# A change to a kernel

A Trainium2 kernel in raw Bass. Each change is traced through the code before it is run; then its result is given, and at the end why.

## The inputs

From the reference program:

~~~python
D_MODEL = 1024
BATCH = 1
SEQ = 512
DEPTH = 1
DEC_BATCH = 8
DEC_SEQ = 4
PAST_LEN = 256
PAGE_SIZE = 128
HEAD_DIM = 64
N_HEADS_FOX = 8
N_HEADS_DIL = 8
W_FOX = N_HEADS_FOX * HEAD_DIM
W_DIL = N_HEADS_DIL * HEAD_DIM
D_MIX = W_FOX + W_DIL
N_IN = 3 * W_FOX + 3 * W_DIL + N_HEADS_FOX
DIL_CONFIGS = ((128, 1), (512, 4), (2048, 16))
MAX_WINDOW = 2048
Q_BLOCK = 128
N_BUCKETS = 32
MAX_DISTANCE = 2048
N_KEYS = 128
N_EXPERTS = N_KEYS * N_KEYS
PEER_HEADS = 8
PEER_TOPK = 16
D_QUERY = 256
PEER_BLOCK = 256
RMS_EPS = 1e-6
FORGET_BIAS_INIT = 3.0
kernel_name = "hymba_fox_dilated_peer_step"
_drawn_inputs = setup_inputs
def setup_inputs(seed: int = 0) -> dict:
    key = jax.random.key(seed)
    ks = jax.random.split(key, 24)
    f32 = jnp.float32
    n_pages = PAST_LEN // PAGE_SIZE
    n_used = DEC_BATCH * n_pages
    n_pool = n_used + max(1, n_used // 4)
    win_buf = min(MAX_WINDOW, PAST_LEN)
    def nrm(k, shape, scale):
        return jax.random.normal(k, shape, f32) * scale
    return {
        "x_prompt": nrm(ks[0], (BATCH, SEQ, D_MODEL), 1.0),
        "x_sample": nrm(ks[1], (DEC_BATCH, DEC_SEQ, D_MODEL), 1.0),
        "cache_k_fox": nrm(ks[2], (DEPTH, n_pool, PAGE_SIZE, N_HEADS_FOX, HEAD_DIM), 1.0),
        "cache_v_fox": nrm(ks[3], (DEPTH, n_pool, PAGE_SIZE, N_HEADS_FOX, HEAD_DIM), 1.0),
        "cache_logf_fox": jax.nn.log_sigmoid(FORGET_BIAS_INIT + nrm(ks[4], (DEPTH, n_pool, PAGE_SIZE, N_HEADS_FOX), 1.0)),
        "cache_k_win": nrm(ks[5], (DEPTH, DEC_BATCH, win_buf, N_HEADS_DIL, HEAD_DIM), 1.0),
        "cache_v_win": nrm(ks[6], (DEPTH, DEC_BATCH, win_buf, N_HEADS_DIL, HEAD_DIM), 1.0),
        "page_table": jax.random.permutation(ks[7], n_pool)[:n_used].reshape(DEC_BATCH, n_pages).astype(jnp.int32),
        "g_attn": 1.0 + nrm(ks[8], (DEPTH, D_MODEL), 0.02),
        "w_in": nrm(ks[9], (DEPTH, D_MODEL, N_IN), D_MODEL ** -0.5),
        "b_fgate": FORGET_BIAS_INIT + nrm(ks[10], (DEPTH, N_HEADS_FOX), 0.1),
        "g_out_fox": 1.0 + nrm(ks[11], (DEPTH, W_FOX), 0.02),
        "g_out_dil": 1.0 + nrm(ks[12], (DEPTH, W_DIL), 0.02),
        "w_out": nrm(ks[13], (DEPTH, D_MIX, D_MODEL), D_MIX ** -0.5),
        "rel_bias": nrm(ks[14], (N_BUCKETS, N_HEADS_DIL), 0.5),
        "g_ffn": 1.0 + nrm(ks[15], (DEPTH, D_MODEL), 0.02),
        "w_query": nrm(ks[16], (DEPTH, D_MODEL, PEER_HEADS * D_QUERY), D_MODEL ** -0.5),
        "sub_keys": nrm(ks[17], (DEPTH, 2, N_KEYS, D_QUERY // 2), (D_QUERY // 2) ** -0.5),
        "u_experts": nrm(ks[18], (DEPTH, N_EXPERTS, D_MODEL), D_MODEL ** -0.5),
        "v_experts": nrm(ks[19], (DEPTH, N_EXPERTS, D_MODEL), (PEER_HEADS * PEER_TOPK) ** -0.5),
        "g_final": 1.0 + nrm(ks[20], (D_MODEL,), 0.02),
    }
def setup_inputs(seed=0):
    import zlib
    import numpy as np
    out = dict(_drawn_inputs(seed))
    spreads = {}
    factors = {'g_out_fox': 16.925, 'g_out_dil': 17.678, 'g_ffn': 30.288, 'g_final': 8.715}
    for name, (base, spread) in spreads.items():
        noise = np.random.default_rng([zlib.crc32(name.encode()), seed]).standard_normal(out[name].shape)
        drawn = base * np.exp(spread * noise) if base else spread * noise
        out[name] = jnp.asarray(drawn.astype(out[name].dtype))
    for name, factor in factors.items():
        out[name] = (out[name] * factor).astype(out[name].dtype)
    return out
~~~

## The kernel

This version passes the check below. Parts that the changes do not touch are left out, as marked.

~~~python
import math
import numpy as np
import concourse.bass as bass
from concourse import mybir
from contextlib import ExitStack
F32 = mybir.dt.float32
F32R = mybir.dt.float32r
U32 = mybir.dt.uint32
BF16 = mybir.dt.bfloat16
ACT = mybir.ActivationFunctionType
ALU = mybir.AluOpType
AX = mybir.AxisListType
P = 128
D = 1024
KD = D // P
SEQ, DEC_B, DEC_S, PAST = 512, 8, 4, 256
PAGE = 128
NS = DEC_B * DEC_S
NT = SEQ + NS
TT = SEQ // P + 1
NTP = TT * P
HALF = NT // 2
HD, NH = 64, 8
# ... lines 24 to 30 left out
SCALE8 = HD ** 0.5
# ... lines 32 to 35 left out
GT = 4
# ... lines 37 to 39 left out
SR = NSLOT // SG
# ... lines 41 to 43 left out
def build(nc, A, O):
# ... lines 45 to 48 left out
    def sb(stack, name, shape, dt=F32, side="left"):
        return stack.enter_context(nc.sbuf_tensor(name, shape, dt, side=side))
    def ps(stack, name, shape):
        return stack.enter_context(nc.psum_tensor(name, shape, F32))
# ... lines 53 to 58 left out
    with ctx:
# ... lines 60 to 65 left out
        mid_hi = sb(persistent, "mid_hi", [P, KD, NT], F32R)
        mid_lo = sb(persistent, "mid_lo", [P, KD, NT], F32R)
# ... lines 68 to 75 left out
        def late_sem(name):
            late_sems.append(nc.alloc_semaphore(name=name))
            return late_sems[-1]
# ... lines 79 to 81 left out
        def pipelined_norm(sems, source, row_of, slot_tiles, gain, stat, root, rtmp, sq, tp, hi, lo):
# ... lines 83 to 121 left out
            def half_split_lo(dve, n):
# ... lines 123 to 125 left out
                nc.vector.tensor_tensor(lo[:, k0:k0 + 4, t * P:t * P + r], tp[n % 3][:, :, :r],
                                        hi[:, k0:k0 + 4, t * P:t * P + r].bitcast(F32), ALU.subtract).then_inc(split_lo, 1)
# ... lines 128 to 168 left out
        def mm3(out, a_hi, a_lo, b_hi, b_lo, first, last):
            nc.tensor.matmul(out, a_hi, b_hi, start=first, stop=False)
            nc.tensor.matmul(out, a_hi, b_lo, start=False, stop=False)
            return nc.tensor.matmul(out, a_lo, b_hi, start=False, stop=last)
        def token_rows_product(st, tag, xhi, xlo, w, wld, w_dram, widths, evacuate, acc):
# ... lines 174 to 181 left out
            def on_scalar(act, chunks=range(w_tiles)):
                for chunk in chunks:
# ... lines 184 to 187 left out
                    nc.scalar.activation(whi[:, u, :, :n], w[:, u, :, :n], ACT.Copy).then_inc(hi_done, 1)
            def split_lo(dve, chunk):
                dve.wait_ge(hi_done, chunk + 1)
                u, n = chunk % 2, widths[chunk]
                nc.vector.tensor_tensor(wlo[:, u, :, :n], w[:, u, :, :n], whi[:, u, :, :n].bitcast(F32),
                                        ALU.subtract).then_inc(lo_done, 1)
# ... lines 194 to 229 left out
        with ExitStack() as st:
            x_in = sb(st, "x_in", [P, TT, D])
            gain = sb(st, "a_gain", [P, D])
# ... lines 233 to 245 left out
            def _(sp):
# ... lines 247 to 250 left out
                sp.dma_start(gain[:], A["g_attn_row"].broadcast_to([P, D])).then_inc(gain_ld, 16)
# ... lines 252 to 268 left out
            norm = pipelined_norm(n_sems, source, row_of, (0, 1), gain, stat, root, rtmp, sq, tp, xhi, xlo)
            @block.scalar
            def _(act):
# ... lines 272 to 274 left out
                def between(n):
# ... lines 276 to 278 left out
                    if n == 7:
                        act.wait_ge(t_mm, 2)
                        nc.scalar.activation(brow[:, :SEQ], bp[:, :SEQ], ACT.Copy, scale=SCALE8).then_inc(t_ev, 1)
                        nc.scalar.activation(brow[:, SEQ:], bp[:, SEQ:], ACT.Copy, scale=SCALE8).then_inc(t_ev, 1)
# ... lines 283 to 310 left out
        with ExitStack() as st:
# ... lines 312 to 332 left out
            def project_on_scalar(act):
                act.sem_inc(ev_done, 2)
                def split(m, u):
                    act.wait_ge(wld[u], 16 * m + 16)
                    act.wait_ge(mm_done, 2 * m + u + 1)
                    nc.scalar.activation(whi[:, u], w[:, u], ACT.Copy).then_inc(hi_done, 1)
                def turn(m, last):
                    split(m, 1)
                    act.wait_ge(mm_done, 2 * m + 3)
                    nc.scalar.activation(qkT[:, 2 * m, :].rearrange("p (a b) -> p a b", a=2),
                                         zp[0][:, :, :HALF], ACT.Copy).then_inc(ev_done, 1)
# ... lines 344 to 351 left out
                    nc.scalar.activation(kz[:].rearrange("p (a b) -> p a b", a=2),
                                         zp[1][:, :, :HALF], ACT.Copy).then_inc(ev_done, 1)
# ... lines 354 to 369 left out
            def project_on_vector(dve):
# ... lines 371 to 373 left out
                def split(m, u):
                    dve.wait_ge(hi_done, 2 * m + u + 1)
                    nc.vector.tensor_tensor(wlo[:, u], w[:, u], whi[:, u].bitcast(F32), ALU.subtract).then_inc(lo_done, 1)
# ... lines 377 to 386 left out
                for k in range(0, KD, 2):
                    pair = slice(k, k + 2)
                    nc.vector.tensor_tensor(wlo[:, 0, pair], w[:, 0, pair], whi[:, 0, pair].bitcast(F32),
                                            ALU.subtract).then_inc(first_split, 1)
                dve.wait_ge(first_split, KD // 2)
# ... lines 392 to 428 left out
        with ExitStack() as st:
# ... lines 430 to 439 left out
            def values_on_scalar(act):
# ... lines 441 to 443 left out
                nc.scalar.activation(ge[:], ga[:], ACT.Exp, scale=-1.0).then_inc(f_act, 1)
# ... lines 445 to 499 left out
        UC = PAST + NS
# ... lines 501 to 508 left out
        T = sb(paged, "T", [P, 4, UC])
# ... lines 510 to 526 left out
        with ExitStack() as st:
# ... lines 528 to 544 left out
            S = [ps(st, f"S{i}", [P, SEQ]) for i in range(4)]
# ... lines 546 to 559 left out
            def attend_on_gpsimd(pool):
# ... lines 561 to 563 left out
                nc.gpsimd.memset(T[:], NEG).then_inc(sam["clear"], 1)
# ... lines 565 to 577 left out
                for g in range(DEC_B // GB):
                    for bi in range(GB):
                        rws = slice(NS * bi, NS * (bi + 1))
                        past = bass.AP(bias_dram.tensor, NH * DIST + SEQ - 1 - PAST, [[DIST, NH], [-1, DEC_S], [1, PAST]])
                        pool.dma_start(T[rws, 2 + g, :PAST], past).then_inc(sam["dil"], 16)
                        new = bass.AP(bias_dram.tensor, NH * DIST + SEQ - 1, [[DIST, NH], [-1, DEC_S], [1, DEC_S]])
                        c0 = PAST + DEC_S * (GB * g + bi)
                        pool.dma_start(T[rws, 2 + g, c0:c0 + DEC_S], new).then_inc(sam["dil"], 16)
# ... lines 586 to 618 left out
            def attend_on_tensor(pe):
                pe.wait_ge(const_ev, 1)
                def scores(s):
# ... lines 622 to 633 left out
                    if j < FOX:
                        for u in range(2):
                            nc.tensor.matmul(S[s % 2 * 2 + u][:, max(i - 1, 0) * P:n], identr[:], causalr[:, 0 if i else P:],
                                             start=False, stop=True, skip_group_check=True).then_inc(s_mm, 1)
                def turn(s):
# ... lines 639 to 647 left out
                    for u in range(2):
                        for k in range(s % QB + 1):
                            cols = slice(k * P, (k + 1) * P)
                            last = nc.tensor.transpose(TE[u][:, cols], E[:, s % RE, u, cols], ident[:])
# ... lines 652 to 682 left out
            def attend_on_vector(dve):
                nc.vector.memset(ones[:], 1.0).then_inc(ones_set, 1)
                def maxima(s):
                    j, i = s // QB, s % QB
                    n = (i + 1) * P
                    for u in range(2):
# ... lines 689 to 694 left out
                        nc.vector.tensor_tensor_reduce(
                            out=E[:, s % RE, u, :n], in0=S[s % 2 * 2 + u][:, :n], in1=bias, scale=-1.0 / SCALE8, scalar=3.0e38,
# ... lines 697 to 705 left out
                def split_lo(j):
                    dve.wait_ge(o_hi, j + 1)
                    nc.vector.scalar_tensor_tensor(mid_lo[:, j, :SEQ], OT[j % 2][:], gO[:, j:j + 1], mid_hi[:, j, :SEQ].bitcast(F32),
                                                   ALU.mult, ALU.subtract).then_inc(o_lo, 1)
# ... lines 710 to 727 left out
            def attend_on_scalar(act):
                act.wait_ge(const_ld, 16)
                nc.scalar.activation(causalr[:], causal[:], ACT.Copy)
                nc.scalar.activation(identr[:], ident[:], ACT.Copy).then_inc(const_ev, 1)
                def exponentials(s):
                    n = (s % QB + 1) * P
                    for u in range(2):
                        act.wait_ge(max_done, 2 * s + u + 1)
                        nc.scalar.activation(E[:, s % RE, u, :n], E[:, s % RE, u, :n], ACT.Exp, bias=negm[:, s, u:u + 1], scale=-1.0,
                                             accum_out=den[:, s, u:u + 1]).then_inc(e_done, 1)
                def split_hi(j):
# ... lines 739 to 745 left out
                    nc.scalar.activation(mid_hi[:, j, :SEQ], OT[j % 2][:], ACT.Copy, scale=gO[:, j:j + 1]).then_inc(o_hi, 1)
                exponentials(0)
                exponentials(1)
                for s in range(STEPS):
                    for u in range(2):
                        if kept_by_scalar(s, u):
                            out, acc = keep_turned(act, s, u)
                            nc.scalar.activation(out, acc, ACT.Copy).then_inc(kept_a, 1)
# ... lines 754 to 782 left out
                attend_on_vector(dve)
        vw = sb(persistent, "vw", [P, GT, D], side="right")
# ... lines 785 to 790 stand in the diff
            o_s = sb(st, "o_s", [NS, D])
            sq_s = sb(st, "sq_s", [NS, 512])
            full_s = sb(st, "full_s", [P, KD, NS])
            hmask = sb(st, "hmask", [P, NH])
            sel = sb(st, "sel", [P, 2, NS])
            L = sb(st, "sL", [P, 2, UC])
            E = sb(st, "sE", [P, 2, UC])
            ET = sb(st, "sET", [P, 2, NPG + 1, P])
            negm = sb(st, "snegm", [P, 4])
# ... lines 800 to 806 stand in the diff
            s = sam
            stats = TP[1][:, NPG, 0:2 * (TT - 1)]
# ... lines 809 to 817 left out
            def _(sp):
                for u in range(2):
                    sp.dma_start(w_out[:, u], A["w_out"][u]).then_inc(w_out_loaded[u], 16)
# ... lines 821 to 829 left out
            def _(dve):
# ... lines 831 to 842 left out
                for g in range(2):
                    dve.wait_ge(s["scan"], g + 1)
                    nc.vector.tensor_scalar(T[:, g, :PAST], lg[:, g, :PAST], -SCALE8, None, ALU.mult).then_inc(s["T"], 1)
                    for bi in range(GB):
                        rws = slice(NS * bi, NS * (bi + 1))
                        c0 = PAST + DEC_S * (GB * g + bi)
                        nc.vector.scalar_tensor_tensor(T[rws, g, c0:c0 + DEC_S], lg[rws, g, PAST:], -SCALE8, newmask[rws],
                                                       ALU.mult, ALU.add).then_inc(s["T"], 1)
                def logits(i):
                    if i == 0:
                        dve.wait_ge(s["T"], 2 * (GB + 1))
                    if i >= 2:
# ... lines 855 to 861 stand in the diff
                    if i + 1 < 4:
                        logits(i + 1)
                    dve.wait_ge(s["t_mm"], i + 1)
                    if i >= 2:
                        dve.wait_ge(s["pv"], i - 1)
# ... lines 867 to 872 stand in the diff
                        dve.wait_ge(s["os"], i - 1)
                    nc.vector.scalar_tensor_tensor(
# ... lines 875 to 877 left out
                nc.vector.tensor_tensor(full_s[:], turned_o, gO[:].unsqueeze(2).broadcast_to([P, KD, NS]), ALU.mult).then_inc(s["turn"], 1)
                dve.wait_ge(s["turn"], 3)
                nc.vector.tensor_tensor(mid_lo[:, :, SEQ:], full_s[:], mid_hi[:, :, SEQ:].bitcast(F32), ALU.subtract)
            @block.scalar
            def _(act):
                for i in range(4):
                    act.wait_ge(s["l"], i + 1)
                    if i >= 2:
# ... lines 886 to 891 stand in the diff
                act.wait_ge(s["stat"], 3)
                for kind in range(2):
# ... lines 894 to 898 left out
                nc.scalar.activation(mid_hi[:, :, SEQ:], full_s[:], ACT.Copy).then_inc(s["turn"], 1)
            @block.tensor
            def _(pe):
                def scores(i):
# ... lines 903 to 907 left out
                    for c in range(4):
                        nc.tensor.matmul(S[i % 2][:, PAST:], qd[kind][:, c, GB * g:GB * (g + 1), :],
                                         qkT[:, 2 * (kind * 4 + c) + 1, SEQ:], start=c == 0, stop=c == 3)
                    pe.wait_ge((kld, kwin)[kind][g], 16 * GB * (NPG, 1)[kind])
                    for c in range(4):
                        for bi in range(GB):
                            b = GB * g + bi
                            last = nc.tensor.matmul(S[i % 2][NS * bi:NS * (bi + 1), :PAST], qd[kind][:, c, b, :], kc[:, b, c, :],
                                                    start=c == 0, stop=c == 3)
                    last.then_inc(s["s_mm"], 1)
                def select(i):
# ... lines 919 to 924 stand in the diff
                                                start=True, stop=True)
                last.then_inc(s["stat"], 1)
                scores(0)
                for i, (kind, g) in enumerate(units):
# ... lines 929 to 933 left out
                    if i >= 2:
                        pe.wait_ge(s["et"], i - 1)
# ... lines 936 to 941 stand in the diff
                    nc.tensor.matmul(OP[i % 2][:], ET[:, i % 2, NPG], v[:, TT - 1, kind * 512:(kind + 1) * 512],
                                     start=True, stop=False, skip_group_check=True)
# ... lines 944 to 954 left out
                for kind in range(2):
                    pe.wait_ge(s["oev"], kind + 1)
# ... lines 957 to 962 stand in the diff
        nc.all_engine_barrier()
        h = sb(persistent, "h", [P, TT, D], side="right")
        tables = ExitStack()
# ... lines 966 to 975 left out
        query = ExitStack()
        x2hi, x2lo = mid_hi, mid_lo
        UR = 4
        uw = sb(query, "uw", [P, UR, KD, P])
        uhi = sb(query, "uhi", [P, 2, KD, P], F32R)
        ulo = sb(query, "ulo", [P, 2, KD, P], F32R)
        ge = sb(query, "gelu_out", [P, 2, TD])
        iota = sb(query, "iota", [P, P])
        pick = ExitStack()
# ... lines 985 to 988 left out
        early = ExitStack()
        w_q = sb(early, "qw", [P, 2, KD, P])
# ... lines 991 to 993 left out
        q_hi = sb(early, "qwhi", [P, 2, KD, P], F32R)
        q_lo = sb(early, "qwlo", [P, 2, KD, P], F32R)
# ... lines 996 to 1008 stand in the diff
            out_lo = sb(st, "po_wlo", [P, 2, KD, CW], F32R)
            partial = sb(st, "po_partial", [P, 2, CW])
            mroot, mtmp = (sb(st, "m_" + n, [P, TT, 2]) for n in ("root", "tmp"))
# ... lines 1012 to 1024 stand in the diff
            return x2r[:, 0] if t == 0 else x2r[:NS, 1] if t == TT - 1 else scaled[:, t - 1]
        def half_of(n):
            t, k0 = n // 2, n % 2 * 4
            return slice(k0, k0 + 4), slice(t * P, t * P + rows(t)), rows(t)
        def out_on_sync(sp):
            sp.dma_start(h[:, 0:TT - 1, :], A["x_prompt"].rearrange("(t p) d -> p t d", p=P)).then_inc(h_loaded, 16)
# ... lines 1031 to 1037 stand in the diff
            sp.dma_start(keys[:], A["sub_keys"]).then_inc(keys_loaded, 16)
            for r in range(UR):
                sp.dma_start(uw[:, r], A["u_experts"][r]).then_inc(u_load[r], 16)
        def out_on_scalar(act):
# ... lines 1042 to 1054 stand in the diff
            split(2)
            split(3)
            for u in range(2):
                act.wait_ge(w_q_loaded[u], 16)
                nc.scalar.activation(q_hi[:, u], w_q[:, u], ACT.Copy).then_inc(po["q_split"], 1)
            for i in range(2):
                act.wait_ge(u_load[i], 16)
                nc.scalar.activation(uhi[:, i], uw[:, i], ACT.Copy).then_inc(u_hi, 1)
            def front_squares(t):
                r = rows(t)
                act.wait_ge(po["out"], FINAL - TT + t + 1)
# ... lines 1066 to 1070 left out
            def last_squares(t):
                r = rows(t)
                act.wait_ge(po["out"], FINAL + t + 1)
# ... lines 1074 to 1076 left out
                nc.scalar.activation(sq2[:r, :CW], h[:r, t, BEFORE:], ACT.Square, accum_out=stat[:r, t:t + 1]).then_inc(fs["squared"], 1)
# ... lines 1078 to 1081 left out
            def split_hi(n):
                k, cols, r = half_of(n)
                act.wait_ge(fs["turned"], n + 1)
                nc.scalar.activation(x2hi[:, k, cols], tp2[n % 3][:, :, :r], ACT.Copy).then_inc(fs["split_hi"], 1)
            def row(t):
                act.wait_ge(fs["inverted"], group_of(t) + 1)
                act.wait_ge(fs["gained"], FINAL + t + 1)
                nc.scalar.activation(x2_row(t), x2_row(t), ACT.Copy, scale=stat[:, t:t + 1]).then_inc(scaled_by["act"], 1)
# ... lines 1090 to 1109 left out
        def out_on_gpsimd(pool):
            def gained(chunk, t):
                r = rows(t)
                cols = slice(chunk * CW, (chunk + 1) * CW)
                pool.wait_ge(po["out"], chunk * TT + t + 1)
                nc.gpsimd.tensor_tensor(x2_row(t)[:r, cols], h[:r, t, cols], gain2[:r, cols], ALU.mult).then_inc(fs["gained"], 1)
            pool.sem_inc(u_lo, 2)
            pool.wait_ge(po["gain"], 16)
            for chunk in range(CHUNKS - 1):
                for t in range(TT):
                    gained(chunk, t)
                    if chunk == CHUNKS - 2 and 1 <= t <= 2:
                        pool.wait_ge(u_hi, t)
                        nc.gpsimd.tensor_tensor(ulo[:, t - 1], uw[:, t - 1], uhi[:, t - 1].bitcast(F32), ALU.subtract).then_inc(u_lo, 1)
            for t in range(TT):
                gained(CHUNKS - 1, t)
            t = TT - 1
            pool.wait_ge(fs["inverted"], group_of(t) + 1)
            pool.wait_ge(fs["gained"], FINAL + t + 1)
# ... lines 1129 to 1135 stand in the diff
                r = rows(t)
                cols = slice(chunk * CW, (chunk + 1) * CW)
                n = chunk * TT + t
                dve.wait_ge(po["mm"], n + 1)
                nc.vector.scalar_tensor_tensor(partial[:r, n % 2], out_acc[t][:r, 0], mstat[:r, t, 0:1], h[:r, t, cols],
                                               ALU.mult, ALU.add).then_inc(po["half"], 1)
                dve.wait_ge(po["half"], n + 1)
                nc.vector.scalar_tensor_tensor(h[:r, t, cols], out_acc[t][:r, 1], mstat[:r, t, 1:2], partial[:r, n % 2],
                                               ALU.mult, ALU.add).then_inc(po["out"], 1)
# ... lines 1145 to 1153 left out
            def split_lo(n):
                k, cols, r = half_of(n)
                dve.wait_ge(fs["split_hi"], n + 1)
                nc.vector.tensor_tensor(x2lo[:, k, cols], tp2[n % 3][:, :, :r], x2hi[:, k, cols].bitcast(F32), ALU.subtract).then_inc(fs["split_lo"], 1)
# ... lines 1158 to 1167 stand in the diff
            dve.wait_ge(po["m_inv"], 1)
            dve.wait_ge(h_loaded, 32)
            for chunk in range(CHUNKS - 1):
                for t in range(TT):
# ... lines 1172 to 1174 left out
                    if chunk == CHUNKS - 2 and t >= TT - 2:
                        u = t - (TT - 2)
                        dve.wait_ge(po["q_split"], u + 1)
                        nc.vector.tensor_tensor(q_lo[:, u], w_q[:, u], q_hi[:, u].bitcast(F32), ALU.subtract).then_inc(q_rest, 1)
# ... lines 1179 to 1201 left out
            for n in range(6, 2 * TT):
                split_lo(n)
# ... lines 1204 to 1219 stand in the diff
                pe.wait_ge(scaled_by[SCALES[t]], SCALES[:t + 1].count(SCALES[t]))
                for n in (2 * t, 2 * t + 1):
# ... lines 1222 to 1224 left out
                    for k in range(4):
                        d = (n % 2 * 4 + k) * P
# ... lines 1227 to 1233 stand in the diff
            for t in range(1, TT - 1):
                turn(t)
            return lambda: turn(TT - 1)
        hidden = ExitStack()
        hp = [ps(hidden, f"hp{i}", [P, SEQ]) for i in range(2)]
# ... lines 1239 to 1242 left out
        def u_split_hi(act, m, i, r):
            act.wait_ge(u_load[r], (m - r) * (16 // UR) + 16)
            act.wait_ge(h_mm, m + 1)
            nc.scalar.activation(uhi[:, i], uw[:, r], ACT.Copy).then_inc(u_hi, 1)
        def u_split_lo(pool, m, i, r):
            pool.wait_ge(u_hi, m + 1)
            nc.gpsimd.tensor_tensor(ulo[:, i], uw[:, r], uhi[:, i].bitcast(F32), ALU.subtract).then_inc(u_lo, 1)
        def hidden_product(pe, m, i, parts=(0, 1)):
# ... lines 1251 to 1253 left out
            for k in range(parts[0] * KD // 2, (parts[-1] + 1) * KD // 2):
                last = mm3(hp[i][:, :TD], uhi[:, i, k], ulo[:, i, k], x2hi[:, k, P:SEQ], x2lo[:, k, P:SEQ],
                           k == 0, k == KD - 1)
# ... lines 1257 to 1279 left out
        far = ExitStack()
# ... lines 1281 to 1290 left out
        names = ("tr", "trev", "cut", "oh", "dist", "first", "mm", "ev", "x2p", "tab", "dot", "act")
# ... lines 1292 to 1316 left out
        def multiply(dve, to, b, out):
            nc.vector.tensor_tensor_reduce(out=buffers[to], in0=buffers[to], in1=x2p[:, b // SG], scale=1.0, scalar=0.0,
                                           op0=ALU.mult, op1=ALU.add, accum_out=out).then_inc(gs["dot"], 1)
        with ExitStack() as st:
# ... lines 1321 to 1342 left out
            with ExitStack() as scores:
                zp = ps(scores, "qzp", [P, 2, SEQ])
                sp_ = ps(scores, "qsp", [P, 8, NK])
            gate = ExitStack()
            gp = [ps(gate, f"ggp{i}", [P, 4, P]) for i in range(2)]
            x2p = ps(gate, "x2p", [P, 2, D])
            turned_slots = [gp[i % 2][:].rearrange("p a n -> p (a n)")[:, :TD] for i in range(3)]
            wld = w_q_loaded
            names = ("hi", "lo", "mm", "ev", "smm", "sev", "read", "topk", "exin", "ex", "sum", "chain", "clr")
# ... lines 1352 to 1357 stand in the diff
                for g in range(1, SG):
                    sp.dma_start(x2r[NS * g:NS * (g + 1), 1], x2r[:NS, 1]).then_inc(x2r_spread, 16)
                sp.dma_start(slot_sum[:], A["slot_sum"]).then_inc(x2r_spread, 16)
                with sp.Fori(0, NH - 1) as j:
                    for u in range(2):
                        sp.wait_ge(qs["lo"], 2 * j + u + 3)
# ... lines 1364 to 1369 left out
                for g in range(SG):
                    cols = slice(g * SR, (g + 1) * SR)
                    sp.dma_start(spread_idx[NS * g:NS * (g + 1), :, 0], sample_idx[:, cols]).then_inc(table_spread, 16)
# ... lines 1373 to 1375 left out
                for g in range(SG):
                    cols = slice(g * SR, (g + 1) * SR)
                    sp.dma_start(spread_gate[NS * g:NS * (g + 1), :, 0], GG[:NS, TT - 1, cols]).then_inc(table_spread, 16)
                for e in range(MIX + UR + 2, QX + UR):
                    u_fetch(sp, RT * NH + e, e % UR)
            def route_on_gpsimd(pool):
                pool.sem_inc(qs["lo"], 4)
                def split(n, u):
                    pool.wait_ge(qs["hi"], n + 1)
                    nc.gpsimd.tensor_tensor(wlo[:, u], w[:, u], whi[:, u].bitcast(F32), ALU.subtract).then_inc(qs["lo"], 1)
# ... lines 1386 to 1402 left out
            def route_on_scalar(act):
# ... lines 1404 to 1408 left out
                def split(n, u, j):
                    act.wait_ge(wld[u], 16 * j + 16)
                    act.wait_ge(qs["mm"], n + 1)
                    nc.scalar.activation(whi[:, u], w[:, u], ACT.Copy).then_inc(qs["hi"], 1)
                def turn(j, last):
                    for u in range(2):
                        n = 2 * j + u
                        act.wait_ge(qs["mm"], n + 3)
                        act.wait_ge(qs["smm"], n + 1)
                        nc.scalar.activation(qT[:, u].rearrange("p (a b) -> p a b", a=2), zp[:, :, :HALF],
                                             ACT.Copy).then_inc(qs["ev"], 1)
# ... lines 1420 to 1423 left out
                        nc.scalar.activation(sc[:, u, 0:TT - 1], sp_[:, 0:TT - 1], ACT.Copy)
                        nc.scalar.activation(sc[:NS, u, TT - 1], sp_[:NS, TT - 1], ACT.Copy).then_inc(qs["sev"], 1)
# ... lines 1426 to 1430 left out
                act.sem_inc(qs["hi"], 2)
# ... lines 1432 to 1434 left out
                for e in range(QX):
                    def slots(i):
                        act.wait_ge(gs["tr"], i + 1)
                        nc.scalar.activation(slotT[:, i], turned_slots[i], ACT.Copy).then_inc(gs["trev"], 1)
# ... lines 1439 to 1444 left out
                    if e < 2:
                        act.wait_ge(qs["sev"], 2 * NH + 1)
                        act.wait_ge(x2r_spread, 16 * SG)
                        nc.scalar.activation(x2p[:, e], x2r[:, e], ACT.Copy).then_inc(gs["x2p"], 1)
# ... lines 1449 to 1452 left out
            def route_on_tensor(pe, last_turn):
                pe.sem_inc(qs["mm"], 2)
                pe.sem_inc(qs["smm"], 2)
                pe.sem_inc(h_mm, 2)
                def query_half(u, f):
                    for k in range(KD):
                        last = mm3(zp[:, f, :HALF], whi[:, u, k], wlo[:, u, k],
                                   x2hi[:, k, f * HALF:(f + 1) * HALF], x2lo[:, k, f * HALF:(f + 1) * HALF],
                                   k == 0, k == KD - 1)
                    return last
                def query(n, u):
                    pe.wait_ge(qs["lo"], n + 3)
                    pe.wait_ge(qs["ev"], n + 1)
                    for k in range(KD):
                        for f in range(2):
                            last = mm3(zp[:, f, :HALF], whi[:, u, k], wlo[:, u, k],
                                       x2hi[:, k, f * HALF:(f + 1) * HALF], x2lo[:, k, f * HALF:(f + 1) * HALF],
                                       k == 0, k == KD - 1)
                    last.then_inc(qs["mm"], 1)
# ... lines 1472 to 1481 left out
                pe.wait_ge(po["out"], FINAL + TT - 1)
# ... lines 1483 to 1489 left out
                query_half(0, 1).then_inc(qs["mm"], 1)
# ... lines 1491 to 1519 left out
            def route_on_vector(dve):
                nc.vector.memset(sc[:], 0.0).then_inc(qs["clr"], 1)
                dve.sem_inc(qs["read"], 1)
# ... lines 1523 to 1543 left out
                    dve.sem_inc(qs["read"], 1)
# ... lines 1545 to 1596 left out
                nc.vector.tensor_tensor(heads, heads, first[:].unsqueeze(2).broadcast_to([P, TT * NH, TOPK]),
                                        ALU.subtract).then_inc(qs["exin"], 1)
# ... lines 1599 to 1629 left out
        MID, FREED, SEAM, UNUSED = 17024, 63552, 99904, 162112
# ... lines 1631 to 1639 left out
        more_v = [nc.alloc_sbuf_tensor_at(f"more_v{i}", [P, D], F32,
                                          offset=(MID, FREED)[i // 2] + after_gates + i % 2 * D * 4) for i in range(GT)]
# ... lines 1642 to 1695 left out
        def round_v(act, m):
            source, landed, count = v_place(m)
            act.wait_ge(landed, count)
            nc.scalar.activation(vhi[:, m % GT], source, ACT.Copy).then_inc(xs["vhi"], 1)
        def rest_of_v(dve, m):
            dve.wait_ge(xs["vhi"], m + 1)
            nc.vector.tensor_tensor(vlo[:, m % GT], v_place(m)[0], vhi[:, m % GT].bitcast(F32), ALU.subtract).then_inc(xs["vlo"], 1)
        def round_a(act, m):
            where, _, i, _ = gates_of(m)
            act.wait_ge(xs["a"], m + 1)
            nc.scalar.activation(ahi[:, m % GT], gates[where][0][:, i], ACT.Copy).then_inc(xs["ahi"], 1)
        def rest_of_a(dve, m):
            where, _, i, _ = gates_of(m)
            dve.wait_ge(xs["ahi"], m + 1)
            nc.vector.tensor_tensor(alo[:, m % GT], gates[where][0][:, i], ahi[:, m % GT].bitcast(F32), ALU.subtract).then_inc(xs["alo"], 1)
# ... lines 1711 to 1730 left out
        def gate_on_tensor(pe):
            pe.sem_inc(gs["mm"], RING)
            def turn(pair, half, last):
                j = 2 * pair + half
                def group(i):
# ... lines 1736 to 1741 left out
                    last.then_inc(gs["mm"], 1)
# ... lines 1743 to 1746 left out
        def gate_on_gpsimd(pool):
# ... lines 1748 to 1776 left out
            pool.wait_ge(gs["mm"], NI * N2 + RING)
# ... lines 1778 to 1780 left out
        def gate_on_vector(dve):
            dve.sem_inc(gs["ev"], 2)
            def build_one_hots(j, i):
# ... lines 1784 to 1786 left out
                dve.wait_ge(gs["mm"], j * N2 + i + 1)
# ... lines 1788 to 1797 left out
            def split_lo(m, i, r):
                dve.wait_ge(u_hi, m + 1)
                nc.vector.tensor_tensor(ulo[:, i], uw[:, r], uhi[:, i].bitcast(F32), ALU.subtract).then_inc(u_lo, 1)
# ... lines 1801 to 1853 left out
        def gate_on_scalar(act):
# ... lines 1855 to 1858 left out
            def first_one_hot(j, i):
                u, r = groups[i]
                act.wait_ge(gs["cut"], 2 * j + u + 1)
                act.wait_ge(gs["mm"], j * N2 + i + 1)
# ... lines 1863 to 1867 left out
                nc.scalar.activation(oh[:, i % RING], oh[:, i % RING], ACT.Relu, scale=-1.0, bias=1.0).then_inc(gs["first"], 1)
            first_one_hot(0, 1)
            def turn(pair, half, last):
# ... lines 1871 to 1879 left out
                def group(i):
# ... lines 1881 to 1885 left out
                    act.wait_ge(gs["mm"], j * N2 + i + RING + 1)
                    nc.scalar.activation(gst[:, u, :, 4 * r:4 * r + 4].rearrange("p i t -> p t i"), gp[i % 2][:],
                                         ACT.Copy).then_inc(gs["ev"], 1)
# ... lines 1889 to 1895 left out
            for e in range(GX):
# ... lines 1897 to 1902 left out
                if e == GX - 2:
                    act.wait_ge(gs["mm"], NI * N2 + RING)
# ... lines 1905 to 1934 left out
        with ExitStack() as st:
            va = {t: ps(st, f"va{t}", [P, 2, SEQ]) for t in (1, 0, 2)}
            acc0 = ps(st, "acc0", [P, D])
            ns = {n: sem("n_" + n) for n in ("ld", "set", "tile", "sample", "first", "sum", "sq", "part", "mean", "root", "inv", "y", "y3", "chain", "out", "gain")}
# ... lines 1939 to 1953 left out
            def final_on_vector(dve):
                def add(t, source):
                    nc.vector.tensor_tensor(h[:rows(t), t], h[:rows(t), t], source, ALU.add).then_inc(ns["sum"], 1)
                def gain(t, cols=slice(0, D)):
                    nc.vector.tensor_tensor(gained[:rows(t), t, cols], h[:rows(t), t, cols], gf[:rows(t), cols], ALU.mult).then_inc(ns["gain"], 1)
# ... lines 1959 to 1985 left out
                for f, cols in enumerate(halves):
                    dve.wait_ge(ns["tile"], 3 + f)
                    nc.vector.tensor_tensor(h[:, LAST, cols], h[:, LAST, cols], va[2][:, f], ALU.add).then_inc(ns["sum"], 1)
# ... lines 1989 to 1998 left out
            def final_on_scalar(act):
                def square(t, count, cols=slice(0, D), more=0):
                    n = column[t] + more
                    nc.scalar.activation(sq[:rows(t), cols], h[:rows(t), t, cols], ACT.Square, accum_out=ssq[:rows(t), n:n + 1]).then_inc(ns["sq"], 1)
# ... lines 2003 to 2007 left out
                def scale(t, g, gains, cols=slice(0, D)):
                    act.wait_ge(ns["inv"], g + 1)
                    act.wait_ge(ns["gain"], gains)
                    n = column[t]
                    nc.scalar.activation(h[:rows(t), t, cols], gained[:rows(t), t, cols], ACT.Copy, scale=ssq[:rows(t), n:n + 1]).then_inc(ns["y"], 1)
                act.wait_ge(xs["s0"], SR * SG + 1)
                nc.scalar.activation(h[:, 0], acc0[:], ACT.Copy).then_inc(ns["first"], 1)
# ... lines 2015 to 2096 left out
            def value_on_tensor(pe):
                def product(c, t, start, stop, parts=(0, 1)):
                    cols = slice(t * P, (t + 1) * P)
# ... lines 2100 to 2186 left out
    kind = np.zeros((2, 2 * NH), np.float32)
# ... lines 2188 to 2212 left out
    onehot, kind = bias_row_constants()
# ... lines 2214 to 2255 left out
~~~

## The check

Each version is built for the chip and then run in the instruction-level simulator with its race detector on. The run must end, and the outputs must be finite and agree with the reference within bounds. A version can fail by a data race, a semaphore race, a deadlock, NaN or inf, wrong values, a read of memory that it has not written, or a refusal by the build. The simulator fills memory that was never written with NaN and refuses most reads of bytes that still belong to an earlier tile. The race detector takes semaphore waits and drains, with what follows from them, as order. Queue order serves between TensorE's matmuls and transposes, except in the row-tile case below; on another engine it does not order a compute instruction's write after an earlier compute instruction's read, whatever the distance. It also counts as data races, when nothing orders them, two engines on one PSUM bank and 32-partition quadrant, reads included; two matmuls from different row tiles of one tiling mode into one bank and quadrant; and two Pool instructions in which different Q7 cores both read or both write the same 16 partitions, the cores being counted from each operand's start partition. A wait on an engine's compute instruction covers its earlier compute instructions. Most reads of SBUF or PSUM bytes last written under another tensor's name are refused, padding included.

## Change 1, to the kernel above

~~~diff
--- before.py
+++ after.py
@@ -785,6 +785,13 @@
         w_out = vw[:].rearrange("p (u c) (k n) -> p u (c k) n", u=2, n=256)
         h_loaded = sem("h_loaded")
         w_out_loaded = [late_sem(f"w_out_ld{u}") for u in range(2)]
+        CW = 256
+        po = {n: late_sem("po_" + n) for n in ("hi", "lo", "mm", "half", "out", "gain", "m_mean", "m_root", "m_chain", "m_inv", "q_split")}
+        FREE_V = 86720
+        early_sums = ExitStack()
+        score_banks = [ps(early_sums, f"po_acc{i}", [P, 2, CW]) for i in range(2)]
+        early_hi, early_lo = (nc.alloc_sbuf_tensor_at("po_early_" + n, [P, KD, CW], F32R, offset=FREE_V + u * KD * CW * 4)
+                              for u, n in enumerate(("hi", "lo")))
         with ExitStack() as st:
             qd[1] = sb(st, "qd1", [P, 4, DEC_B, NS])
             scan_ones = sb(st, "sones", [P, PAST + DEC_S])
@@ -800,7 +807,7 @@
             den = sb(st, "sden", [P, 4])
             rden = sb(st, "srden", [P, 4])
             Om = sb(st, "sOm", [P, 2, 512])
-            S = [ps(st, f"sS{i}", [P, UC]) for i in range(2)]
+            S = [bank[:].rearrange("p a n -> p (a n)")[:, :UC] for bank in score_banks]
             TP = [ps(st, f"sTP{i}", [P, NPG + 1, P]) for i in range(2)]
             OP = [ps(st, f"sOP{i}", [P, 512]) for i in range(2)]
             OS = [ps(st, f"sOS{i}", [NS, 512]) for i in range(2)]
@@ -855,7 +862,7 @@
                         dve.wait_ge(s["e"], i - 1)
                     dve.wait_ge(s["s_mm"], i + 1)
                     nc.vector.tensor_tensor_reduce(
-                        out=L[:, i % 2], in0=S[i % 2][:], in1=T[:, i], scale=-1.0 / SCALE8, scalar=3.0e38,
+                        out=L[:, i % 2], in0=S[i % 2], in1=T[:, i], scale=-1.0 / SCALE8, scalar=3.0e38,
                         op0=ALU.add, op1=ALU.min, accum_out=negm[:, i:i + 1]).then_inc(s["l"], 1)
                 logits(0)
                 for i in range(4):
@@ -867,6 +874,9 @@
                     nc.vector.tensor_copy(ET[:, i % 2, :NPG], TP[i % 2][:, :NPG])
                     nc.vector.tensor_copy(ET[:NS, i % 2, NPG], TP[i % 2][:NS, NPG]).then_inc(s["et"], 1)
                     nc.vector.reciprocal(rden[:, i:i + 1], den[:, i:i + 1]).then_inc(s["r"], 1)
+                    if i == 0:
+                        dve.wait_ge(po["hi"], 1)
+                        nc.vector.tensor_tensor(early_lo[:], w_out[:, 0], early_hi[:].bitcast(F32), ALU.subtract).then_inc(po["lo"], 1)
                     dve.wait_ge(s["r"], i + 1)
                     dve.wait_ge(s["pv"], i + 1)
                     if i >= 2:
@@ -886,6 +896,9 @@
                         act.wait_ge(s["t_mm"], i - 1)
                     nc.scalar.activation(E[:, i % 2], L[:, i % 2], ACT.Exp, bias=negm[:, i:i + 1], scale=-1.0,
                                          accum_out=den[:, i:i + 1]).then_inc(s["e"], 1)
+                    if i == 0:
+                        act.wait_ge(w_out_loaded[0], 16)
+                        nc.scalar.activation(early_hi[:], w_out[:, 0], ACT.Copy).then_inc(po["hi"], 1)
                 for kind in range(2):
                     act.wait_ge(s["os"], 2 * kind + 2)
                     nc.scalar.activation(o_s[:, kind * 512:(kind + 1) * 512], OS[kind][:], ACT.Copy).then_inc(s["oev"], 1)
@@ -919,6 +932,16 @@
                     kind, g = units[i]
                     pe.wait_ge(s["om"], i + 1)
                     nc.tensor.matmul(OS[kind][:], sel[:, g], Om[:, i % 2], start=g == 0, stop=g == 1).then_inc(s["os"], 1)
+                def early_product(t, kind):
+                    if kind == 0:
+                        pe.wait_ge(s["l"], 3 + t)
+                    pe.wait_ge(po["lo"], 1)
+                    cols = slice(t * P, (t + 1) * P)
+                    for k in range(4 * kind, 4 * kind + 4):
+                        last = mm3(score_banks[t][:, kind], mid_hi[:, k, cols], mid_lo[:, k, cols], early_hi[:, k], early_lo[:, k],
+                                   k == 4 * kind, k == 4 * kind + 3)
+                    if kind == 1:
+                        last.then_inc(po["mm"], 1)
                 for t in range(TT - 1):
                     for kind in range(2):
                         last = nc.tensor.matmul(stats[:, 2 * t + kind:2 * t + kind + 1], sqsum[:, kind, t * P:(t + 1) * P], ones[:, 0:1],
@@ -936,6 +959,8 @@
                     for b in range(NPG):
                         nc.tensor.transpose(TP[i % 2][:, b], E[:, i % 2, b * P:(b + 1) * P], ident[:])
                     nc.tensor.transpose(TP[i % 2][:NS, NPG], E[:, i % 2, PAST:], ident[:]).then_inc(s["t_mm"], 1)
+                    if i >= 1:
+                        early_product((i - 1) // 2, (i - 1) % 2)
                     pe.wait_ge(s["et"], i + 1)
                     if i >= 2:
                         pe.wait_ge(s["om"], i - 1)
@@ -957,6 +982,7 @@
                     for k in range(4 * kind, 4 * kind + 4):
                         last = nc.tensor.transpose(turned_o[:, k], o_s[:, k * P:(k + 1) * P], ident[:NS, :NS])
                 last.then_inc(s["turn"], 1)
+                early_product(1, 1)
         paged.close()
         attn.close()
         nc.clear_and_free_semaphores(brief_sems)
@@ -996,13 +1022,10 @@
         u_load = [sem(f"u_load{i}") for i in range(UR)]
         x2r_spread = sem("x2r_spread")
         u_hi, u_lo, h_mm, gelu_done, q_rest = (sem(n) for n in ("u_hi", "u_lo", "h_mm", "gelu_done", "q_rest"))
-        CW = 256
         CHUNKS = D // CW
         BEFORE = D - CW
         FINAL = (CHUNKS - 1) * TT
         NORM_GROUPS = ((0, 2), (2, 4), (4, TT))
-        PIECES = 4
-        PIECE = KD // PIECES
         with ExitStack() as st:
             gain2 = sb(st, "f_gain", [P, D])
             out_hi = sb(st, "po_whi", [P, 2, KD, CW], F32R)
@@ -1012,13 +1035,13 @@
             stat, part_sum, root2, rtmp2 = (sb(st, "f_" + n, [P, TT]) for n in ("stat", "part", "root", "rtmp"))
             sq2 = sb(st, "f_sq", [P, BEFORE])
             scaled = sb(st, "f_scaled", [P, TT - 2, D])
-            out_acc = [ps(st, f"po_acc{t}", [P, 2, CW]) for t in range(TT)]
+            out_acc = score_banks + [ps(st, f"po_acc{t}", [P, 2, CW]) for t in range(2, TT)]
             tp2 = [ps(st, f"f_tp{i}", [P, 4, P]) for i in range(3)]
-            po = {n: late_sem("po_" + n) for n in ("hi", "lo", "mm", "half", "out", "gain", "m_mean", "m_root", "m_chain", "m_inv", "q_split")}
             fs = {n: late_sem("f_" + n) for n in ("cleared", "front", "squared", "based", "meaned", "rooted", "inverted", "gained", "turned",
                                                   "split_hi", "split_lo", "chain")}
             scaled_by = {n: late_sem("f_rows_" + n) for n in ("dve", "act", "pool")}
             SCALES = ("dve", "act", "dve", "act", "pool")
+        early_sums.close()
         def group_of(t):
             return next(g for g, (a, b) in enumerate(NORM_GROUPS) if t < b)
         def x2_row(t):
@@ -1031,7 +1054,7 @@
             sp.dma_start(h[:NS, TT - 1, :], A["x_sample"]).then_inc(h_loaded, 16)
             sp.dma_start(gain2[:], A["g_ffn_row"].broadcast_to([P, D])).then_inc(po["gain"], 16)
             for chunk in range(2, CHUNKS):
-                sp.wait_ge(po["lo"], chunk - 2 + PIECES)
+                sp.wait_ge(po["lo"], chunk - 1)
                 sp.dma_start(w_out[:, chunk % 2], A["w_out"][chunk]).then_inc(w_out_loaded[chunk % 2], 16)
             for u in range(2):
                 sp.dma_start(w_q[:, u], A["w_query"][u]).then_inc(w_q_loaded[u], 16)
@@ -1042,13 +1065,9 @@
             act.sem_inc(gelu_done, 2)
             def split(chunk):
                 act.wait_ge(w_out_loaded[chunk % 2], 16 * (chunk // 2 + 1))
-                if chunk >= 2:
+                if chunk > 2:
                     act.wait_ge(po["mm"], (chunk - 1) * TT)
                 nc.scalar.activation(out_hi[:, chunk % 2], w_out[:, chunk % 2], ACT.Copy).then_inc(po["hi"], 1)
-            act.wait_ge(w_out_loaded[0], 16)
-            for p in range(PIECES):
-                k = slice(p * PIECE, (p + 1) * PIECE)
-                nc.scalar.activation(out_hi[:, 0, k], w_out[:, 0, k], ACT.Copy).then_inc(po["hi"], 1)
             split(1)
             act.wait_ge(po["m_mean"], 1)
             nc.scalar.activation(mroot[:], mstat[:], ACT.Sqrt).then_inc(po["m_root"], 1)
@@ -1129,7 +1148,7 @@
             nc.gpsimd.tensor_scalar(x2_row(t), x2_row(t), stat[:rows(t), t:t + 1], None, ALU.mult).then_inc(scaled_by["pool"], 1)
         def out_on_vector(dve):
             def split(chunk):
-                dve.wait_ge(po["hi"], chunk + PIECES)
+                dve.wait_ge(po["hi"], chunk + 1)
                 nc.vector.tensor_tensor(out_lo[:, chunk % 2], w_out[:, chunk % 2], out_hi[:, chunk % 2].bitcast(F32),
                                         ALU.subtract).then_inc(po["lo"], 1)
             def add_to_h(chunk, t):
@@ -1158,10 +1177,6 @@
             nc.vector.tensor_scalar(mstat[:], mstat[:], 1.0 / (NH * HD), EPS, ALU.mult, ALU.add).then_inc(po["m_mean"], 1)
             nc.vector.memset(part_sum[:], 1.0)
             nc.vector.memset(stat[:], 1.0).then_inc(fs["cleared"], 1)
-            for p in range(PIECES):
-                k = slice(p * PIECE, (p + 1) * PIECE)
-                dve.wait_ge(po["hi"], p + 1)
-                nc.vector.tensor_tensor(out_lo[:, 0, k], w_out[:, 0, k], out_hi[:, 0, k].bitcast(F32), ALU.subtract).then_inc(po["lo"], 1)
             split(1)
             dve.wait_ge(po["m_root"], 1)
             rsqrt_refined(dve, mstat[:], mroot[:], mtmp[:], po["m_chain"]).then_inc(po["m_inv"], 1)
@@ -1204,16 +1219,15 @@
         def out_on_tensor(pe):
             def products(chunk, t):
                 cols = slice(t * P, t * P + rows(t))
-                if t == 0 and chunk:
-                    pe.wait_ge(po["lo"], chunk + PIECES)
+                if t == 0:
+                    pe.wait_ge(po["lo"], chunk + 1)
                 if chunk:
                     pe.wait_ge(po["out"], (chunk - 1) * TT + t + 1)
                 for kind in range(2):
                     for k in range(4 * kind, 4 * kind + 4):
-                        if t == 0 and chunk == 0 and k % PIECE == 0:
-                            pe.wait_ge(po["lo"], k // PIECE + 1)
+                        w_hi, w_lo = (out_hi[:, chunk % 2, k], out_lo[:, chunk % 2, k]) if chunk else (early_hi[:, k], early_lo[:, k])
                         last = mm3(out_acc[t][:rows(t), kind], mid_hi[:, k, cols], mid_lo[:, k, cols],
-                                   out_hi[:, chunk % 2, k], out_lo[:, chunk % 2, k], k == 4 * kind, k == 4 * kind + 3)
+                                   w_hi, w_lo, k == 4 * kind, k == 4 * kind + 3)
                 last.then_inc(po["mm"], 1)
             def turn(t):
                 r = rows(t)
@@ -1227,7 +1241,7 @@
                         last = nc.tensor.transpose(tp2[n % 3][:, k, :r], x2_row(t)[:r, d:d + P], ident[:r, :r])
                     last.then_inc(fs["turned"], 1)
             for chunk in range(CHUNKS):
-                for t in range(TT):
+                for t in range(0 if chunk else 2, TT):
                     products(chunk, t)
                     if chunk == CHUNKS - 1 and t == TT - 2:
                         turn(0)
@@ -1352,6 +1366,7 @@
             qs = {n: sem("q_" + n) for n in names}
             qs["c"] = keys_loaded
             def route_on_sync(sp):
+                sp.wait_ge(po["mm"], TT)
                 sp.dma_start(iota[:], A["iota"]).then_inc(qs["c"], 16)
                 assert RT % UR == 0 and QX % UR == 0
                 sp.wait_ge(scaled_by["pool"], 1)
~~~

### Trace

1. Hunks, in order.
- CW, the `po` semaphores, `FREE_V = 86720`, two 2 KiB PSUM tensors `score_banks`, and fixed-address `early_hi`/`early_lo` are added.
- `S` becomes a view of those banks, and the logits read drops `[:]`.
- DVE gains the `early_lo` subtract. ScalarE gains the `early_hi` copy.
- PE gains `early_product`, called four times.
- In the output phase, PIECES goes, `out_acc` reuses `score_banks`, and the `po["lo"]` and `po["hi"]` thresholds shift. The chunk 0 splits are removed, and chunk 0 products start at t=2.
- `route_on_sync` gains a wait on `po["mm"]` ≥ 5 before the iota load.

2. PSUM space. `score_banks` is 2 × [P,2,256] F32, one bank each. With TP (3·128·4 = 1536 B, a bank each), OP and OS that makes 2+2+2+2 = 8. In the output phase it is 2 + 3 `out_acc` + 3 `tp2` = 8. `early_sums.close()` follows the inner `with`, so the nesting is LIFO. UC is 288, inside the 512 columns.

3. Does the first early product overwrite scores still being read? Units 0 and 2 use bank 0, 1 and 3 use bank 1. The calls are i=1: (0,0), i=2: (0,1), i=3: (1,0), tail: (1,1). (0,0) waits `s["l"]` ≥ 3, so logits(2), the last reader of bank 0, is complete. (1,0) waits ≥ 4, so logits(3) has read bank 1. The kind 1 calls follow on the same PE. No later `scores` targets the bank, because only scores(3) remains and it uses bank 1. That side is ordered.

4. Written bits. `mm3` starts at k==4·kind. The start of kind 1 clears the bits of the whole bank and quadrants. The Trainium skill's PSUM page says bits, not data, are cleared, and the kind 0 group is already stopped at k=3. Columns 0:256 keep their sum.

5. Can the new waits form a cycle? At i=1 PE waits `l` ≥ 3 and `po["lo"]` ≥ 1. DVE in trip 0 runs logits(1), copies ET, waits `po["hi"]` ≥ 1, subtracts, then waits `pv` ≥ 1, which PE raises in trip 0 before (0,0) is reached. ScalarE, after the first exponential, waits `w_out_loaded[0]` ≥ 16, fed by the printed DMAs of `sp`. DVE then enters trip 1 and runs logits(2), needing `s_mm` ≥ 3. The score lookahead is among the omitted lines, but (0,0) waits `l` ≥ 3, which logits(2) raises, so scores(2) must be issued before (0,0). For (1,0), logits(3) runs at the start of DVE trip 2, before PE's trip 3 call. No cycle.

6. Operands. `early_hi` is F32R, written by ScalarE from loaded `w_out`; `early_lo` is F32R, written by DVE after `po["hi"]`. PE reads both after `po["lo"]` ≥ 1, which covers `early_hi` through DVE's wait. K and M are 128, N is 256. Prompt columns of `mid_hi` and `mid_lo` are read while this phase writes columns from SEQ on: disjoint bytes.

7. Where are the fixed bytes? Each tensor is 8·256·4 = 8192 B: `early_hi` 86720–94912, `early_lo` 94912–103104. Together 16384 B equals four 4096 B tiles, matching `v[:, 0:4]` if v starts there; the sample phase's printed read is `v[:, TT - 1]`. The v declaration is left out.

8. What lies there later? FREED to SEAM is 99904−63552 = 36352 = `uw` 16384 + `uhi` 8192 + `ulo` 8192 + `ge` 3072 + `iota` 512. That fits `uw` 63552–79936, `uhi` to 88128, `ulo` to 96320, `ge` to 99392, `iota` to 99904. So `uhi[:,1]`, `ulo`, `ge`, `iota` and the first 3200 B after SEAM overlap the early tensors, which PE still reads for t=2..4 of chunk 0.

9. `uhi[:,1]` is written after `split(3)` on ScalarE, which waits `po["mm"]` ≥ 2·TT = 10; chunk 0 is complete at 5. `ulo` on Pool waits `u_hi`, so it inherits that. `ge` takes the Gelu of the hidden product's output, which needs `uhi`. `iota` is loaded by DMA after the added `po["mm"]` ≥ TT. All four are closed.

10. What of 99904–103104? It belongs to `pick`, or `early` behind it. The `keys` and `w_q` DMAs wait only `po["lo"]` ≥ 2, which does not imply mm ≥ 5; x2r's first write follows `po["out"]` ≥ 1, possible after mm = 1. If one of these stood at that place it would race with PE reads of `early_lo`. The declarations of `pick` are left out, so no collision can be shown. The iota guard shows that overlap was considered.

11. Removed waits. The chunk 0 piece waits vanish with the pieces. PE's chunk 0 now begins at t=2 without a `lo` wait, but `early_product` already waited `po["lo"]` ≥ 1 on PE. Counts: hi = 1 early, 2 for chunk 1; DVE waits chunk+1. lo likewise. `sp` for chunk 2 waits lo ≥ 1: both readers of `w_out[:,0]` are done. Chunk 3 waits lo ≥ 2.

12. ScalarE's `split(2)` has no mm wait. `out_hi[:,0]` and `out_lo[:,0]` now have no chunk 0 user, since chunk 0 reads the early tensors. `split(3)` waits mm ≥ 10, after chunk 1's products. Correct.

13. mm: (0,1)→1, (1,1)→2, t=2..4 → 3,4,5, matching DVE's `n + 1`. Chunk 1, t=0 waits `out` ≥ 1 before rewriting bank 0. The `po` semaphores are `late_sem`, and the printed clear names `brief_sems`, a different list.

14. `turned_o`'s bank is left out; the printed lines do not put it in S.

15. Weighing: no printed line shows a fault. The riskiest new access is PE reading `early_lo` for t=2..4 over bytes later given to `ulo`, `iota` and `pick`; `split(3)`'s mm ≥ 10 and the added mm ≥ TT close the visible part. The unseen 3200 B of `pick` remain, and would give a data race. The forecast is a pass.

Verdict before the run: it passes the check (chance of passing: 72 in 100).

### Result

The version passed the check.

## Why change 1 passed

A near version read memory that it had not written, or went out of bounds:

~~~text
RuntimeError: Attempt to read data for psum tensor po_acc0 (id: 30) accessed memory that's potentially conflicting with
  - sS0 (line 52, 
~~~

From that version to this one:

~~~diff
--- before.py
+++ after.py
@@ -789,4 +789,6 @@
         po = {n: late_sem("po_" + n) for n in ("hi", "lo", "mm", "half", "out", "gain", "m_mean", "m_root", "m_chain", "m_inv", "q_split")}
         FREE_V = 86720
+        early_sums = ExitStack()
+        score_banks = [ps(early_sums, f"po_acc{i}", [P, 2, CW]) for i in range(2)]
         early_hi, early_lo = (nc.alloc_sbuf_tensor_at("po_early_" + n, [P, KD, CW], F32R, offset=FREE_V + u * KD * CW * 4)
                               for u, n in enumerate(("hi", "lo")))
@@ -806,5 +808,4 @@
             rden = sb(st, "srden", [P, 4])
             Om = sb(st, "sOm", [P, 2, 512])
-            score_banks = [ps(st, f"sS{i}", [P, 2, CW]) for i in range(2)]
             S = [bank[:].rearrange("p a n -> p (a n)")[:, :UC] for bank in score_banks]
             TP = [ps(st, f"sTP{i}", [P, NPG + 1, P]) for i in range(2)]
@@ -1035,5 +1036,5 @@
             sq2 = sb(st, "f_sq", [P, BEFORE])
             scaled = sb(st, "f_scaled", [P, TT - 2, D])
-            out_acc = [ps(st, f"po_acc{t}", [P, 2, CW]) for t in range(TT)]
+            out_acc = score_banks + [ps(st, f"po_acc{t}", [P, 2, CW]) for t in range(2, TT)]
             tp2 = [ps(st, f"f_tp{i}", [P, 4, P]) for i in range(3)]
             fs = {n: late_sem("f_" + n) for n in ("cleared", "front", "squared", "based", "meaned", "rooted", "inverted", "gained", "turned",
@@ -1041,4 +1042,5 @@
             scaled_by = {n: late_sem("f_rows_" + n) for n in ("dve", "act", "pool")}
             SCALES = ("dve", "act", "dve", "act", "pool")
+        early_sums.close()
         def group_of(t):
             return next(g for g, (a, b) in enumerate(NORM_GROUPS) if t < b)
~~~

The easiest place to break is the handover of two PSUM banks between phases. `early_product` writes chunk 0 sums for t=0 and t=1 into `score_banks` during the sample phase. The next phase starts chunk 0 at t=2, so the first read of `out_acc[0]` and `out_acc[1]` must find those earlier sums.

Three places keep this right. `score_banks = [ps(early_sums, ...)]` allocates the tensors on a stack outside the inner `with`. `out_acc = score_banks + [...]` then hands over the same tensors, and `early_sums.close()` comes after the other accumulators are allocated.

The near version allocated the banks as `sS{i}` on the inner `st` and later made a new `po_acc{t}` for every t. Its message reports a read of `po_acc0` that conflicts with `sS0`. The reader is likely the vector `scalar_tensor_tensor` in `add_to_h` for chunk 0, t=0; the message does not name it.

The deciding rule comes from the stated check, and the message agrees: most reads of bytes last written under another tensor's name are refused. What the near version would give on a chip is not run.

Within the banks, `pe.wait_ge(s["l"], 3 + t)` holds the sums back until the last logits read of each bank.

The trace in hindsight. The forecast was right. 

Step 3 decided the bank ordering, and step 13 the `mm` counts. Steps 1 and 2 saw the reuse and the nesting of the scopes, but no step tested under which name the sums are written and later read, which is where the near version failed.

Step 5 rested partly on left-out score lookahead lines. Steps 7 and 8 inferred the places of `v`, `uw` and `iota` from sizes. Step 10 left 3200 B after SEAM open and step 14 left the bank of `turned_o`. The result settles both for this checker: it reported no race or conflict there.

To carry over. When a change computes sums in one phase and reads them in the next, check that one tensor object, under one name, is allocated across both scopes, and that the last earlier reader of its bank is waited for before the first new write.
